# A change to a kernel

A Trainium2 kernel in raw Bass. Each change is traced through the code before it is run; then its result is given, and at the end why.

## The inputs

From the reference program:

~~~python
D_MODEL = 1024
BATCH = 1
SEQ = 256
DEPTH = 2
DEC_BATCH = 8
DEC_SEQ = 1
PAST_LEN = 2048
PAGE_SIZE = 128
N_EVEN = (DEPTH + 1) // 2
N_ODD = DEPTH // 2
GLA_HEADS = 4
GLA_DV = D_MODEL // 2 // GLA_HEADS
GLA_DK = GLA_DV // 2
GLA_KW = GLA_HEADS * GLA_DK
GLA_VW = GLA_HEADS * GLA_DV
GLA_GATE_RANK = 16
GLA_TAU = 16.0
GLA_CHUNK = 16
CONV_CH = D_MODEL // 2
CONV_WIDTH = 31
IN0_SIZES = (GLA_KW, GLA_KW, GLA_VW, GLA_VW, GLA_GATE_RANK, 2 * CONV_CH)
IN0_WIDTH = sum(IN0_SIZES)
MIX0_WIDTH = GLA_VW + CONV_CH
POOL_WINDOWS = (2, 4, 8, 16)
POOL_GROUPS = len(POOL_WINDOWS)
POOL_GC = D_MODEL // POOL_GROUPS
POOL_BUF = max(POOL_WINDOWS) - 1
MOE_GROUPS = 4
MOE_EXPERTS = 4
MOE_TOPK = 2
MOE_FF = 512
ALPHA = (2 * DEPTH) ** 0.25
BETA = (8 * DEPTH) ** -0.25
LN_EPS = 1e-5
kernel_name = "hybrid_gla_conformer_pool_hmoe_step"
~~~

The reference program's inputs, by name, type and shape:

~~~text
x_prompt: float32 [1, 256, 1024]
x_sample: float32 [8, 1, 1024]
state_gla: float32 [1, 8, 4, 64, 128]
state_conv: float32 [1, 8, 30, 512]
state_pool: float32 [1, 8, 15, 1024]
c_prompt: float32 [1, 1024]
c_sample: float32 [8, 1024]
w_ada: float32 [2, 2, 1024, 3072]
b_ada: float32 [2, 2, 3072]
ln_g: float32 [2, 2, 1024]
ln_b: float32 [2, 2, 1024]
w_in_even: float32 [1, 1024, 2576]
w_a2: float32 [1, 16, 256]
b_a: float32 [1, 256]
gla_norm_g: float32 [1, 512]
conv_w: float32 [1, 31, 512]
conv_b: float32 [1, 512]
conv_ln_g: float32 [1, 512]
conv_ln_b: float32 [1, 512]
w_out_even: float32 [1, 1024, 1024]
w_grp_pool: float32 [1, 4, 256, 256]
pool_scale: float32 [1, 1024]
w_out_odd: float32 [1, 1024, 1024]
w_coarse: float32 [2, 1024, 4]
b_coarse: float32 [2, 4]
w_fine: float32 [2, 4, 1024, 4]
b_fine: float32 [2, 4, 4]
w_gate: float32 [2, 4, 4, 1024, 512]
w_up: float32 [2, 4, 4, 1024, 512]
w_down: float32 [2, 4, 4, 512, 1024]
~~~

## The kernel

This version passes the check below. Parts that the changes do not touch are left out, as marked.

~~~python
from contextlib import ExitStack
import numpy as np
import concourse.bass as bass
from concourse import mybir
F32 = mybir.dt.float32
I32 = mybir.dt.int32
BF16 = mybir.dt.bfloat16
ALU = mybir.AluOpType
ACT = mybir.ActivationFunctionType
AX_X = mybir.AxisListType.X
P = 128
D = 1024
# ... lines 13 to 15 left out
T = SEQ + NS
TT = 3
# ... lines 18 to 23 left out
EXPERTS = 16
FF = 512
KF = FF // P
C = 32
MAXCH = EXPERTS + (2 * T) // C + 1
STEPS = (T + C - 1) // C
# ... lines 30 to 36 left out
ADA_UNITS, ADA_FRONT = 6, 4
# ... lines 38 to 40 left out
K_ID, K_ONE, K_TRI = 0, 128, 256
# ... lines 42 to 44 left out
K_BASE = K_SLOT + C
# ... lines 46 to 60 left out
def load_plan():
    plan = [(("ada", i), i) for i in range(4)]
    plan += [(("in", n), s) for n, s in (("qk", 4), ("ug", 5), ("ua", 0), ("v", 1), ("g", 2))]
    plan += [(("ada", 4), 3), (("ada", 5), 4), (("out0", 0), 5), (("out0", 1), 0)]
    plan += [(("ada", 6 + i), s) for i, s in enumerate((1, 2, 3, 4))]
    plan += [(("ada", 12), 1), ((0, 1, 0), 6), (("ada", 13), 2), (("ada", 10), 5), (("ada", 11), 0), ((0, 1, 1), 7),
             (("ada", 14), 3), ((0, 0, 0), 4), ((0, 0, 1), 5), ((0, 1, 2), 8), ((0, 0, 2), 0)]
    plan += [((0, e, i), SETS[0][e % 3][i]) for e in range(2, EXPERTS) for i in range(3)]
    plan += [(("ada", 15), 1), (("ada", 16), 2), (("ada", 17), 3), (("out1", 0), 4), (("out1", 1), 5), (("ada", 18), 0),
             (("ada", 19), 1), (("ada", 20), 2), (("ada", 21), 3), ((1, 0, 0), 6), ((1, 0, 1), 7), (("ada", 22), 4),
             (("ada", 23), 5), ((1, 1, 0), 0), ((1, 1, 1), 1), ((1, 1, 2), 2), ((1, 0, 2), 8)]
# ... lines 72 to 80 left out
def shape_constants():
# ... lines 82 to 91 left out
    for q in range(4):
        k[C * q:C * (q + 1), K_TOKENS + SEQ + NS * q:K_TOKENS + SEQ + NS * (q + 1)] = SEQ + 1 + np.arange(NS)
    k[:, K_TOKENS + SEQ:K_TOKENS + SEQ + 4 * NS][k[:, K_TOKENS + SEQ:K_TOKENS + SEQ + 4 * NS] == 0] = -1.0
    k[:, K_SLOT:K_SLOT + C] = np.arange(C) - C
    k[:, K_BASE:K_BASE + MAXCH + 2] = C * np.arange(MAXCH + 2)
    k[:, K_NCH] = -1.0
    k[:, K_NCH + 1:K_NCH + STEPS] = C * np.arange(1, STEPS)
# ... lines 99 to 128 left out
def build(nc, I, O):
    with ExitStack() as ctx:
# ... lines 131 to 141 left out
        ada = sb("ada", [P, 4, 24, 9])
        cT = sb("cT", [P, KD * 9 + 23])
        ada_rows = sb("ada_rows", [P, 2, 2 * P])
# ... lines 145 to 152 left out
        acc, t2, h = (big[:, a:a + KD * T].rearrange("p (k t) -> p k t", k=KD)
# ... lines 154 to 172 left out
        hf, t1f, t2f, af = (b[:, :, :].rearrange("p k t -> p (k t)") for b in (h, t1, t2, acc))
# ... lines 174 to 191 left out
        rstd4 = la[:, 0, :]
# ... lines 193 to 212 left out
        both = part(2 * TT * C).rearrange("p (i t c) -> p i t c", i=2, t=TT)
        pk = part(TT * C).rearrange("p (t c) -> p t c", t=TT)
        NCH = MAXCH + 1
        hot_r = t1f[:, 0:2 * TT * C].rearrange("p (i t c) -> p i t c", i=2, t=TT)
# ... lines 217 to 241 left out
        tab = [sb(f"chunk_table{l}", [P, EXPERTS + 1], I32) for l in range(2)]
        bounds = [sb(f"expert_bounds{l}", [P, 6], I32) for l in range(2)]
        onef = sb("onef", [P, EXPERTS])
        epsb = sb("epsb", [P, 1])
        rowsA = t2f[:, 0:3 * P].rearrange("p (a n) -> p a n", a=3)
        ident = con[:, K_ID:K_ID + P]
        ones = con[:, K_ONE:K_ONE + P]
        tri = con[:, K_TRI:K_TRI + P]
# ... lines 250 to 256 stand in the diff
        POOLED = bank[6][:, 0:KD * NS]
        LN_SUM, LN_VAR = [bank[i][:, 0:T] for i in (4, 0, 0, 0)], [bank[i][:, 0:T] for i in (5, 1, 1, 1)]
        GU, HT, TABS = bank[0][:, 0:2 * P], bank[0][:, 2 * P:3 * P], bank[0][:, 3 * P:4 * P]
        GATH, Y, TURN = bank[1][:, 0:2 * P], bank[1][:, 2 * P:4 * P], bank[7][:, 0:2 * P]
        SUM = [bank[2 + i // 2][:, SEQ * (i % 2):SEQ * (i % 2 + 1)] for i in range(KD)]
        SAMPLES, SAMPLES_T = bank[6][:, 0:DK], bank[6][:, P:2 * P]
        MEAN_PART, VAR_PART = ([bank[i][:, 0:T] for i in n] for n in ((5, 0, 1, 0), (0, 4, 4, 4)))
        LOGITS, LOGITS_S = [bank[i][0:20, 0:SEQ] for i in (0, 4)], [bank[i][0:20, 0:NS] for i in (1, 5)]
        ACT_TILES = 6
        GROUPS = (3, 0, 1, 2)
        GROUP_TILES = [2 * g + c for g in GROUPS for c in range(2)]
# ... lines 268 to 277 left out
        def E(name):
            if name not in ev:
                ev[name] = sem(name)
            return ev[name]
        def unit_free(eng, name):
            for n in last_held(name):
                if n[0] == "ada":
# ... lines 285 to 301 left out
        def ada_slice(i):
            s, n = divmod(i, ADA_UNITS)
            return ksplit(I["w_ada"][s // 2, s % 2][:, FF * n:FF * (n + 1)])
        def unit_source(name):
            kind, n = name
            if kind == "ada":
# ... lines 308 to 351 left out
        def _(sp):
# ... lines 353 to 380 left out
            for name in ORDER[:ORDER.index(("ada", 12)) + 1]:
# ... lines 382 to 386 left out
            sp.wait_ge(E("out0_src"), HEADS)
            sp.wait_ge(E("cn_silu"), CC)
            fill_expert(0, 1, 0)
            for i in (13, 10, 11):
                unit_free(sp, ("ada", i))
                fill(("ada", i))
            sp.wait_ge(E("out0_done"), KD)
            fill_expert(0, 1, 1)
            unit_free(sp, ("ada", 14))
            fill(("ada", 14))
# ... lines 397 to 408 left out
            for i in range(3):
                sp.wait_ge(M[0]["gu_done" if i < 2 else "down_done"], chunks14)
                fill(("ada", 15 + i))
# ... lines 412 to 416 left out
            fill(("ada", 18))
            for i in range(19, 22):
                unit_free(sp, ("ada", i))
                fill(("ada", i))
# ... lines 421 to 423 left out
            for i in range(22, 24):
                unit_free(sp, ("ada", i))
                fill(("ada", i))
# ... lines 427 to 436 left out
        def _(pe):
            mm, tr = nc.tensor.matmul, nc.tensor.transpose
            pending = []
            def ada_unit(i, columns=True):
                if i == 0:
                    pe.wait_ge(E("cT_ready"), 1)
                if i >= 1:
                    pe.wait_ge(E("ada_rows_copied"), i)
                unit_ready(pe, ("ada", i))
                w = slot(("ada", i), KD)
# ... lines 447 to 453 stand in the diff
                    ada_columns()
                pending.append(i)
            def ada_columns():
                if not pending:
                    return
                i = pending.pop(0)
                s, n = divmod(i, ADA_UNITS)
                taken = [p[:2] for p in PIECES].index((s, n)) if (s, n) in [p[:2] for p in PIECES] else 0
                if taken:
# ... lines 463 to 469 stand in the diff
                n = len(src)
                for i in range(n):
                    last = mm(dst, ones, src[i], start=(i == 0), stop=(i == n - 1))
                last.then_inc(E(name), 1)
            def partial_sums(dst, src, tiles, first):
                for q, m in enumerate(tiles):
                    last = mm(dst[C * q:C * (q + 1), :], ones[:, 0:C], src[:, m, :], start=first is not False, stop=not first,
                              tile_position=(0, C * q))
                return last
            def spread_sum(n, dst, name):
                pe.wait_ge(E("ln_part_copied"), n)
                mm(dst, ones, ln_part[:, :], start=True, stop=True).then_inc(E(name), 1)
# ... lines 482 to 493 left out
            def layer_norm_var(idx):
                for half in range(2):
                    pe.wait_ge(E("ln_sq"), 4 * idx + 2 * half + 2)
                    last = partial_sums(VAR_PART[idx], t2, range(4 * half, 4 * half + 4), not half)
                last.then_inc(E("ln_part_done"), 1)
            def layer_norm_spread(idx):
                spread_sum(2 * idx + 2, LN_VAR[idx], "ln_var")
            def token_major(use, src):
                for t in range(TT):
                    n = min(P, T - t * P)
                    for hf in range(2):
                        b = bank[2 * t + hf]
                        for m in range(4):
                            last = tr(b[0:n, P * m:P * (m + 1)], src[:, 4 * hf + m, t * P:t * P + n], ident)
                        last.then_inc(E("tm_tr"), 1)
            def token_major_out():
                for hf in range(2):
                    pe.wait_ge(E("ln_h"), 3 * ACT_TILES + 4 * hf + 4)
                    for t in range(TT):
                        n = min(P, T - t * P)
                        b = bank[2 + 3 * hf + t]
                        for m in range(4):
                            last = tr(b[0:n, P * m:P * (m + 1)], x[:, 4 * hf + m, t * P:t * P + n], ident)
                        last.then_inc(E("tm_tr"), 1)
            def routing(l):
                for k in range(KD):
                    if k == ACT_TILES:
                        pe.wait_ge(E("h_samples"), 2 * l + 1)
                        for i in range(KD):
                            last = mm(LOGITS_S[l], wr[:, l, i, :], h[:, i, SEQ:T], start=(i == 0), stop=(i == KD - 1))
                        last.then_inc(E("route_logits"), 1)
                    h_ready(pe, 2 * l, k)
                    last = mm(LOGITS[l][:, 0:SEQ], wr[:, l, k, :], h[:, k, 0:SEQ], start=(k == 0), stop=(k == KD - 1))
                last.then_inc(E("route_logits"), 1)
                pe.wait_ge(E("route_lg"), 2 * l + 2)
                for t in range(TT):
                    last = tr(ROUTE[:, 20 * t:20 * t + 20], lgt[:, P * t:P * (t + 1)], ident[0:20, 0:20])
                last.then_inc(E("route_logits"), 1)
            def ranks(l):
                pe.wait_ge(E("route_mask"), l + 1)
                flat = mask4.rearrange("p t n -> p (t n)")
                mm(RANKS, tri, flat, start=True, stop=False)
                for t in range(1, TT + 1):
                    last = mm(RANKS[:, EXPERTS * t:], ones, flat[:, 0:EXPERTS * (TT + 1 - t)], start=False, stop=(t == TT))
                last.then_inc(E("route_ranks"), 1)
            def moe(l):
                m = M[l]
                def gather(n):
                    pe.wait_ge(m["picked"], n)
                    for t in range(TT):
                        for q in range(4):
                            last = mm(GATH[C * q:C * (q + 1), :], pk[:, t, :], htm[:, t, 2 * P * q:2 * P * (q + 1)],
                                      start=(t == 0), stop=(t == TT - 1), tile_position=(0, C * q))
# ... lines 547 to 552 left out
                def tables():
                    pe.wait_ge(m["hots_ready"], l + 1)
                    for n in range(2 * TT):
                        i, t = divmod(n, TT)
                        for q in range(4):
                            last = mm(TABS[C * q:C * (q + 1), 0:2 * NCH], hot_r[:, i, t, :],
                                      hot_c[:, i, t].rearrange("p b c -> p (b c)"), start=(n == 0),
                                      stop=(n == 2 * TT - 1), tile_position=(0, C * q))
                    last.then_inc(m["tabs_done"], 1)
                def gate_up(wgu, ks):
                    for k in ks:
                        for q in range(4):
                            c0 = FF * k + P * q
                            last = mm(GU[C * q:C * (q + 1), :].rearrange("p (a n) -> p a n", a=2),
                                      hgc[:, P * (k % 2) + C * (k // 2):P * (k % 2) + C * (k // 2 + 1)],
                                      wgu[:, :, c0:c0 + P], start=(k == 0), stop=(k == KD - 1),
                                      tile_position=(0, C * q))
                    return last
                def down(wd):
                    for q in range(4):
                        for dq in range(4):
                            last = mm(Y[C * dq:C * (dq + 1), :], hidt[:, C * q:C * (q + 1)],
                                      wd[:, q, 2 * P * dq:2 * P * (dq + 1)], start=(q == 0), stop=(q == 3),
                                      tile_position=(0, C * dq))
                    last.then_inc(m["down_done"], 1)
                def clear_sums(*which):
                    nothing, finite = ysb.bitcast(BF16), con[:, 0:2 * P].bitcast(BF16)
                    for b in which:
                        n = 2 * NS * 4 if b == 6 else 2 * SEQ
                        mm(bank[b][:, 0:n], nothing[:, 0:P], finite[:, 0:n], start=True, stop=False)
                def sample_sums(n, final=False):
                    pe.wait_ge(m["scat_ready"], n)
                    pe.wait_ge(m["y_copied"], n)
                    for q in range(4):
                        mm(SAMPLES[C * q:C * (q + 1), :], sct[:, SEQ:], ysb[:, DK * q:DK * (q + 1)], start=False, stop=final,
                           tile_position=(0, C * q))
                def scatter(n, final=False):
                    for b in range(2):
                        for dq in range(4):
                            r = slice(C * dq, C * (dq + 1))
                            last = mm(SUM[2 * dq + b], ysb[r, P * b:P * (b + 1)], sct[r, 0:SEQ], start=False, stop=final and b == 1,
                                      tile_position=(C * dq, 0))
                    last.then_inc(m["scattered"], 1)
                pe.wait_ge(E("tm_a"), 2 * TT * (l + 1))
                pe.wait_ge(m["zeroed"], l + 1)
# ... lines 598 to 605 stand in the diff
                    pe.sem_inc(m[n], 1)
                pe.wait_ge(m["table_ready"], l + 1)
                pe.wait_ge(m["bounds_ready"], l + 1)
                def expert(j, lo, hi, both_filled, filled):
                    s = SETS[l][j]
                    wgu, wd = (ring, late)[s[0] >= RING][:, s[0] % RING:s[0] % RING + 2], slot((l, j, 2), KF)
                    with pe.Fori(lo, hi) as g:
                        g1, g2 = pe.snap(g + 1), pe.snap(g + 2)
# ... lines 614 to 646 left out
            ada_unit(0)
# ... lines 648 to 660 left out
            for i in range(1, ADA_FRONT):
                ada_unit(i)
            ada_columns()
            def z_tile(i):
# ... lines 665 to 668 left out
                if name == "alr":
                    pe.wait_ge(s_small, 16 * N_SMALL)
                    for k in range(KD):
                        pe.wait_ge(E("h0_ready"), k + 1)
                        last = mm(o[0:16, 0:T], walr[:, k, :], h[:, k, :], start=(k == 0), stop=(k == KD - 1))
                elif name == "la":
                    z_free(pe, 0)
                    last = mm(o[:, 0:T], wa2[0:16, P * n:P * (n + 1)], alr[0:16, :], start=True, stop=True)
                else:
# ... lines 678 to 680 left out
                    for k in range(KD):
                        last = mm(o[:, 0:T], w[:, k, P * n:P * (n + 1)], h[:, k, :],
                                  start=(k == 0), stop=(k == KD - 1))
                last.then_inc(E("z_done"), 1)
            def level(s):
# ... lines 686 to 691 left out
                for hd in range(HEADS):
                    o, r = bank[2 * (s % 2) + hd % 2], slice(DK * (hd % 2), DK * (hd % 2 + 1))
                    for tt in range(n):
                        tq = tt if s <= LEVELS else 1
                        c0 = P * (n * (hd // 2) + tt)
                        last = mm(o[:, c0:c0 + P], ks[r, hd // 2, P * tt:P * (tt + 1)],
                                  qs[r, hd // 2, P * tq:P * (tq + 1)], start=True, stop=True)
# ... lines 699 to 708 left out
            for tt in range(2):
                for hd in range(HEADS):
                    last = tr(bank[2 + tt][:, P * hd:P * (hd + 1)], v_[:, hd, P * tt:P * (tt + 1)], ident)
                last.then_inc(E("attention_step"), 1)
            for hd in range(HEADS):
                last = tr(bank[7][0:NS, P * hd:P * (hd + 1)], v_[:, hd, SEQ:T], ident)
# ... lines 715 to 717 left out
            for c in range(CC):
                for i in range(2):
                    last = mm(bank[4][:, NS * c:NS * (c + 1)], conv_prod[0:4 * HIST, i, P * c:P * (c + 1)],
# ... lines 721 to 725 left out
            def spread_v(i):
                if i >= 2:
                    pe.wait_ge(E("vb_taken"), i - 1)
                for bb in range(2):
                    b = 2 * i + bb
                    for r in range(2):
                        last = mm(bank[2 + i % 2][DK * r:DK * (r + 1), SEQ * bb:SEQ * (bb + 1)].rearrange(
# ... lines 733 to 738 left out
            for hd in range(HEADS):
                o = bank[hd // 2][:, SEQ * (hd % 2):SEQ * (hd % 2 + 1)]
                mm(o.rearrange("p (b t) -> p b t", b=2), vtm[:, 0, P * hd:P * (hd + 1)], att[:, hd, 0:3:2, :],
                   start=True, stop=False)
                last = mm(o[:, P:SEQ], vtm[:, 1, P * hd:P * (hd + 1)], att[:, hd, 1, :], start=False, stop=True)
# ... lines 744 to 757 left out
            for hd in range(HEADS):
                r = slice(DK * (hd % 2), DK * (hd % 2 + 1))
                for tt in range(2):
                    last = mm(GFIN[r, DV * (hd // 2):DV * (hd // 2 + 1)], kltm[:, 2 * (hd // 2) + tt, r],
                              vtm[:, tt, P * hd:P * (hd + 1)], start=(tt == 0), stop=(tt == 1))
            last.then_inc(E("attention_step"), 1)
            pe.wait_ge(E("o_copied"), 2)
            for i in range(2):
                last = mm(bank[(1, 7)[i]][:, :], ones, t1[:, 2 * i:2 * i + 2, 0:SEQ], start=True, stop=True)
            ada_unit(4)
            pe.wait_ge(E("state_new"), 1)
            for a in range(2):
                for b in range(NS):
                    for hd in (2 * a, 2 * a + 1):
                        r = slice(DK * (hd % 2), DK * (hd % 2 + 1))
                        last = mm(bank[2 + hd % 2][:, NS * a + b:NS * a + b + 1], state[r, b, DV * a:DV * (a + 1)],
                                  q_[r, a, SEQ + b:SEQ + b + 1], start=True, stop=True)
            last.then_inc(E("attention_step"), 1)
            ada_unit(5, False)
            pe.wait_ge(E("os_copied"), 2)
            mm(bank[5][:, 0:HEADS * NS], ones, t1[:, 0:4, SEQ:T], start=True, stop=True).then_inc(E("norm_sums"), 1)
# ... lines 779 to 782 left out
            mm(bank[3][:, 0:T], ones, ln_part[:, :], start=True, stop=True).then_inc(E("norm_sums"), 1)
            pe.wait_ge(E("norm_sq"), 1)
            partial_sums(bank[0][:, 0:T], t2, range(HEADS), None).then_inc(E("norm_sums"), 1)
            pe.wait_ge(E("norm_sq"), 3)
            partial_sums(bank[4][:, 0:T], t2[:, CC:], range(CC), None).then_inc(E("norm_sums"), 1)
            ada_columns()
            pe.wait_ge(E("cn_part_copied"), 2)
            mm(bank[4][:, 0:T], ones, ln_part[:, :], start=True, stop=True).then_inc(E("norm_sums"), 1)
            ada_columns()
            ada_unit(6)
            pe.wait_ge(E("on_rec"), 1)
            for hd in range(HEADS):
# ... lines 795 to 802 stand in the diff
                        pe.wait_ge(E(name + "_taken"), m - 3)
                    if m % 4 == 0:
                        unit_ready(pe, (name, m // 4))
                    w = slot((name, m // 4), KD)
                    for i, k in enumerate(order):
                        if m == 0:
                            pe.wait_ge(*src_ready(i))
                        last = mm(bank[b0 + m % 4][:, 0:T], w[:, k, P * (m % 4):P * (m % 4 + 1)], src[:, k, :],
                                  start=(i == 0), stop=(i == KD - 1))
                    last.then_inc(E(name + "_done"), 1)
                    if m == 5:
                        layer_norm_sum(idx, 0)
                    if m in units:
# ... lines 816 to 837 stand in the diff
            moe(0)
# ... lines 839 to 846 stand in the diff
                last = mm(POOLED[:, NS * k:NS * (k + 1)], pbuf[0:NS * PBUF, P * k:P * (k + 1)],
                          con[0:NS * PBUF, K_SELP + NS * (k // 2):K_SELP + NS * (k // 2 + 1)], start=True, stop=True)
            last.then_inc(E("pool_hist_done"), 1)
            ada_unit(16)
            h_ready(pe, 1, ACT_TILES - 1)
            h_ready(pe, 1, KD - 1)
            pe.wait_ge(E("h_samples"), 2)
            for k in range(KD):
                last = tr(bank[k // 4][0:PBUF + NS, P * (k % 4):P * (k % 4 + 1)], h[:, k, SEQ - PBUF:T], ident)
            last.then_inc(E("pool_rows_tr"), 1)
            ada_unit(17)
            for i, m in enumerate(GROUP_TILES):
                g, hf = m // 2, m % 2
# ... lines 860 to 862 left out
                for c in range(2):
                    last = mm(bank[4 + i % 4][:, 0:T], wgrp[:, g, c, P * hf:P * (hf + 1)], t1[:, 2 * g + c, :],
                              start=(c == 0), stop=(c == 1))
                last.then_inc(E("grp_done"), 1)
            ada_columns()
            pe.wait_ge(E("prow_copied"), 2)
            pe.wait_ge(E("grp_copied"), 5)
            projection("out1", 2, t2, 4, lambda i: (E("grp_copied"), i + 1), GROUP_TILES, {3: 18, 5: 19})
# ... lines 871 to 876 stand in the diff
            pe.wait_ge(E("logits_zeroed"), 2)
# ... lines 878 to 888 stand in the diff
            layer_norm_var(3)
            layer_norm_spread(3)
            token_major_out()
        @block.scalar
        def _(act):
            fn = nc.scalar.activation
            A = Steps(act, act_n)
            def copy(dst, src, signal=None, scale=1.0):
                return A(fn(dst, src, ACT.Copy, scale=scale), signal)
            def ada_unit(i):
# ... lines 899 to 905 stand in the diff
            act.wait_ge(E("htm_zeroed"), 1)
            act.dma_start(htm[0:NS, 2, :], I["x_sample"][:, 0, :]).then_inc(s_x, 16)
            for _, r, c, src in VEC_ROWS:
                act.dma_start(rowsA[r:r + src.shape[0], c, :], src).then_inc(s_rows, 16)
            ada_unit(0)
            for k in range(KD):
                act.wait_ge(E("opening_tr"), k + 3)
                copy(x[:, k, :], bank[k % 4][:, 0:T], E("x_copied"), scale=ALPHA)
            for i in range(1, ADA_FRONT):
                ada_unit(i)
            def z_tile(i):
# ... lines 917 to 919 left out
                if name == "alr":
                    copy(alr[0:16, :], b[0:16, 0:T], E("z_copied_a"))
                elif name == "qk" and n < 2:
                    copy(q_[:, n, :], b[:, 0:T], E("z_copied_a"), scale=DK ** -0.5)
                elif name == "qk":
                    copy(k_[:, n - 2, :], b[:, 0:T], E("z_copied_a"))
                elif name == "ug":
                    A(fn(sg[:, n, :], b[:, 0:T], ACT.Sigmoid), E("z_copied_a"))
                elif name == "v":
                    copy(v_[:, n, :], b[:, 0:T], E("z_copied_a"))
# ... lines 930 to 947 left out
            def taps(n0, n1):
                for n in range(n0, n1):
# ... lines 950 to 973 left out
            for tt in range(2):
                act.wait_ge(*attended(f"v_tr{tt}"))
                copy(vtm[:, tt, :], bank[2 + tt][:, :], E("vtm_copied"))
            act.wait_ge(*attended("vs_tr"))
            copy(vstm[0:NS, :], bank[7][0:NS, :], E("vs_copied"))
# ... lines 979 to 983 left out
            for i in range(2):
                copy(t1[:, 2 * i:2 * i + 2, 0:SEQ], bank[i][:, :].rearrange("p (a t) -> p a t", a=2), E("o_copied"))
            act.wait_ge(*attended("kl_tr"))
            copy(kltm, bank[7][:, :].rearrange("p (a n) -> p a n", a=4), E("kl_copied"))
            taps(55, NSHARED)
            act.wait_ge(*attended("conv_rows_tr"))
            copy(conv_rows[0:HIST + NS, :], bank[5][0:HIST + NS, :], E("conv_rows_copied"))
            act.wait_ge(*attended("gfin_done"))
            copy(gfin, GFIN.rearrange("p (a n) -> p a n", a=2), E("gfin_copied"))
            ada_unit(4)
            act.wait_ge(*attended("os_done"))
            for r in range(2):
                copy(t1[:, r:4:2, SEQ:T], bank[2 + r][:, 0:2 * NS].rearrange("p (a t) -> p a t", a=2), E("os_copied"))
            ada_unit(5)
# ... lines 998 to 1003 left out
            copy(ln_part[:, :], bank[3][:, 0:T], E("cn_part_copied"))
            act.wait_ge(E("norm_c"), 1)
            A(fn(t2[:, 0:4, :], t1[:, 0:4, :], ACT.Square), E("norm_sq"))
            for p in range(2):
                act.wait_ge(E("norm_c"), p + 2)
                c = slice(4 + 2 * p, 6 + 2 * p)
                A(fn(t2[:, c, :], t1[:, c, :], ACT.Square), E("norm_sq"))
            act.wait_ge(E("norm_sums"), 4)
            A(fn(rstd4, bank[0][:, 0:T], ACT.Sqrt, scale=1.0 / DV, bias=epsb[:, 0:1]), E("norm_std"))
            act.wait_ge(E("norm_sums"), 5)
# ... lines 1014 to 1027 stand in the diff
                copy(ln_part[:, :], MEAN_PART[idx], E("ln_part_copied"))
# ... lines 1029 to 1036 stand in the diff
                A(fn(stat[:, :], LN_VAR[idx], ACT.Sqrt, scale=1.0 / (C * D), bias=epsb[:, 0:1]), E("ln_std"))
                for i in units[1:]:
                    ada_unit(i)
                if idx < 3:
                    act.wait_ge(E("modulation"), idx + 1)
                for m in range(KD if idx == 3 else ACT_TILES):
                    act.wait_ge(E("ln_n"), 4 * idx + m // 2 + 1)
                    if idx == 3:
                        A(fn(x[:, m, :], t1[:, m, :], ACT.Identity, scale=ln_gain(idx, m), bias=ln_bias(idx, m)), E("ln_h"))
                    else:
                        A(fn(h[:, m, 0:SEQ], t1[:, m, 0:SEQ], ACT.Identity, scale=ada[:, s, KD + m, 0:1],
                             bias=ada[:, s, m, 0:1]), E("ln_h"))
                if idx == 1:
                    act.wait_ge(E("ln_n"), 4 * idx + 4)
                    ada_unit(16)
                    for i, m in enumerate(GROUP_TILES):
                        A(fn(x[:, m, :], t1[:, m, :], ACT.Identity, scale=ln_scaled[:, 0, KD + m:KD + m + 1],
                             bias=ln_scaled[:, 1, KD + m:KD + m + 1]), E("x_copied"))
                        if i == 3:
                            ada_unit(17)
            def token_major(use, dst, t):
                n = min(P, T - t * P)
                for hf in range(2):
                    act.wait_ge(E("tm_tr"), 6 * use + 2 * t + hf + 1)
                    copy(dst[0:n, t, :].rearrange("p (k m i) -> p m k i", k=KD, m=KD)[:, 4 * hf:4 * (hf + 1)],
                         bank[2 * t + hf][0:n, :].rearrange("p (m i k) -> p m k i", m=4, k=KD), E("tm_a"))
# ... lines 1063 to 1069 left out
            def moe(l):
                m = M[l]
                act.wait_ge(m["gathered"], 1)
                copy(gath, GATH, m["gath_copied"])
                act.wait_ge(m["turned"], 1)
                copy(hgc, TURN, m["chunk_ready"])
# ... lines 1076 to 1090 left out
            def route(l, units):
                routing_logits(l)
                token_major(l, htm, 0)
                routing_exp(l, 1)
                token_major(l, htm, 1)
                routing_exp(l, 2)
                if l:
                    act.wait_ge(E("mix0_stored"), 2)
                token_major(l, htm, 2)
                for i in units:
# ... lines 1101 to 1107 stand in the diff
            act.wait_ge(E("pool_rows_tr"), 1)
            for i in range(2):
                copy(prow[0:PBUF + NS, 512 * i:512 * (i + 1)], bank[i][0:PBUF + NS, :], E("prow_copied"))
            for i, m in enumerate(GROUP_TILES):
                act.wait_ge(E("grp_done"), i + 1)
                A(fn(t2[:, m, :], bank[4 + i % 4][:, 0:T], ACT.Identity, scale=vec[:, V_PS + m:V_PS + m + 1]),
                  E("grp_copied"))
            ada_unit(18)
            ada_unit(19)
            warm_up(ACT.Sqrt)
            layer_norm(2, (20, 21))
            route(1, (22, 23))
# ... lines 1120 to 1122 left out
            for t in range(TT):
                n = min(P, T - t * P)
                act.wait_ge(E("tm_tr"), 12 + t + 1)
                copy(outb[0:n, t, 0:512], bank[2 + t][0:n, :], E("tm_a"))
        @block.vector
        def _(dve):
            v = nc.vector
            S = Steps(dve, dve_n)
            def tt(out, a, b, op, signal=None):
                return S(v.tensor_tensor(out, a, b, op), signal)
            def ts(out, a, s1, s2, op0, op1, signal=None):
                return S(v.tensor_scalar(out, a, s1, s2, op0, op1), signal)
            def stt(out, a, s, b, op0, op1, signal=None):
                return S(v.scalar_tensor_tensor(out=out, in0=a, scalar=s, in1=b, op0=op0, op1=op1), signal)
# ... lines 1137 to 1147 left out
            S(v.memset(cT[:, 9 * KD:], 0.0))
            S.sync()
            both = ident.rearrange("p (k h w) -> p k h w", k=2, h=2)[:, :, :, 0:9]
            tt(fold, both[:, 0], both[:, 1], ALU.add)
            S(v.tensor_copy(cT[:, 0:9 * KD], bank[5][:, 0:9 * KD]), E("cT_ready"))
            dve.wait_ge(E("opening_tr"), 2)
            S(v.tensor_copy(vec[:, :], bank[4][:, 0:V_ALL]))
            S.sync()
            for i, c0 in enumerate((V_LNG, V_LNB)):
                one_op(ln_scaled[:, i, :], vec[:, c0:c0 + 3 * KD], ALPHA, ALU.mult)
            def ada_copy(s, first):
# ... lines 1159 to 1166 stand in the diff
                    one_op(ada[:, s, 2 * KD:, :], ada[:, s, 2 * KD:, :], 1.0, ALU.add)
                elif n1 == 4 * ADA_FRONT:
                    ts(ada[:, s, KD:2 * KD, :], ada[:, s, KD:2 * KD, :], 1.0, 1.0 / ALPHA, ALU.add, ALU.mult)
            def fold_norm(s):
                g, b = (ln_scaled[:, i, KD * (s - 1):KD * s].unsqueeze(2).broadcast_to([P, KD, 9]) for i in range(2))
                shift, scale, spare = (ada[:, s, KD * i:KD * (i + 1), :] for i in range(3))
                S.sync()
                tt(spare, scale, b, ALU.mult)
# ... lines 1175 to 1177 left out
            def modulate0():
                S.sync()
                tt(h[:, :, SEQ:T], x[:, :, SEQ:T], ada[:, 0, KD:2 * KD, 1:9], ALU.mult)
                S.sync()
                tt(h[:, :, SEQ:T], h[:, :, SEQ:T], ada[:, 0, 0:KD, 1:9], ALU.add)
                for k in range(KD):
                    ts(h[:, k, 0:SEQ], x[:, k, 0:SEQ], ada[:, 0, KD + k, 0:1], ada[:, 0, k, 0:1], ALU.mult, ALU.add,
                       E("h0_ready"))
            def projected(name, s, b0):
                S.sync()
                for m in range(KD):
                    dve.wait_ge(E(name + "_done"), m + 1)
                    src = bank[b0 + m % 4][:, 0:T]
                    tt(stat[:, NS * m:NS * (m + 1)], src[:, SEQ:T], ada[:, s, 2 * KD + m, 1:9], ALU.mult)
                    stt(t1[:, m, 0:SEQ], src[:, 0:SEQ], ada[:, s, 2 * KD + m, 0:1], x[:, m, 0:SEQ], ALU.mult, ALU.add,
# ... lines 1193 to 1200 left out
            def layer_norm(idx):
                dve.wait_ge(E("ln_sum"), idx + 1)
                for p in range(4):
                    stt(t1[:, 2 * p:2 * p + 2, :], LN_SUM[idx].unsqueeze(1).broadcast_to([P, 2, T]), -1.0 / (C * D),
                        (t1, x)[idx % 2][:, 2 * p:2 * p + 2, :], ALU.mult, ALU.add, E("ln_c"))
                def modulation():
                    ada_copy(idx + 1, 3 if idx == 1 else 0)
# ... lines 1208 to 1222 left out
                tt(h[:, :, SEQ:T], t1[:, :, SEQ:T], ada[:, s, KD:2 * KD, 1:9], ALU.mult)
                S.sync()
                tt(h[:, :, SEQ:T], h[:, :, SEQ:T], ada[:, s, 0:KD, 1:9], ALU.add, E("h_samples"))
                for k in range(ACT_TILES, KD):
                    ts(h[:, k, 0:SEQ], t1[:, k, 0:SEQ], ada[:, s, KD + k, 0:1], ada[:, s, k, 0:1], ALU.mult, ALU.add,
# ... lines 1228 to 1233 left out
            ada_copy(0, 0)
# ... lines 1235 to 1244 left out
            stt(la, la, 0.0, la2, ALU.min, ALU.subtract)
# ... lines 1246 to 1297 left out
            def taps(i0, i1):
                for c, j in tap_order[i0:i1]:
# ... lines 1300 to 1302 left out
                    else:
                        dve.wait_ge(*newest[c])
                        stt(t1[:, 4 + c, 0:SEQ], glu[:, c, j:j + SEQ], tap(j, c), t1[:, 4 + c, 0:SEQ], ALU.mult, ALU.add,
# ... lines 1306 to 1359 left out
            for i in range(2):
                stt(t1[:, 2 * i:2 * i + 2, 0:SEQ], bank[(1, 7)[i]][:, :].rearrange("p (a t) -> p a t", a=2), -1.0 / DV,
                    t1[:, 2 * i:2 * i + 2, 0:SEQ], ALU.mult, ALU.add)
            stt(t1[:, 0:4, SEQ:T], bank[5][:, 0:HEADS * NS].rearrange("p (a t) -> p a t", a=4), -1.0 / DV,
                t1[:, 0:4, SEQ:T], ALU.mult, ALU.add, E("norm_c"))
            dve.wait_ge(E("norm_sums"), 3)
            for p in range(2):
                c = slice(4 + 2 * p, 6 + 2 * p)
                stt(t1[:, c, :], bank[3][:, 0:T].unsqueeze(1).broadcast_to([P, 2, T]), -1.0 / (C * FF), t1[:, c, :],
# ... lines 1369 to 1371 left out
            tt(acc[:, 0:4, :], t1[:, 0:4, :], g_, ALU.mult)
            dve.wait_ge(E("norm_std"), 1)
            S(v.reciprocal(rstd4, rstd4), E("on_rec"))
            dve.wait_ge(E("norm_std"), 2)
            S(v.reciprocal(stat[:, :], stat[:, :]))
            S.sync()
            for p in range(2):
                c = slice(4 + 2 * p, 6 + 2 * p)
                tt(t1[:, c, :], t1[:, c, :], stat[:, :].unsqueeze(1).broadcast_to([P, 2, T]), ALU.mult, E("cn_hat"))
            dve.wait_ge(E("on_spread"), 1)
            for hd in range(HEADS):
                stt(acc[:, hd, :], bank[hd][:, 0:T], 1.0 / C, acc[:, hd, :], ALU.mult, ALU.mult, E("out0_src"))
            ada_copy(0, 4)
            projected("out0", 0, 0)
            dve.wait_ge(E("mix0_stored"), 1)
            clear_chunk(0)
            layer_norm(0)
            def token_major(use, dst):
                for t in range(TT):
                    n = min(P, T - t * P)
                    dve.wait_ge(E("tm_tr"), 6 * use + t + 4)
                    S(v.tensor_copy(dst[0:n, t, 512:1024], bank[5 + t][0:n, :]), E("tm_d"))
            def first_of(out, eq, top):
# ... lines 1395 to 1400 left out
            def routing(l):
# ... lines 1402 to 1431 left out
                stt(f2, b1, -FAR, d2, ALU.mult, ALU.add)
# ... lines 1433 to 1435 left out
                tt(eq, f2, wide(m2), ALU.is_equal)
                first_of(b2, eq, top)
                S.sync()
                for i, b in enumerate((b1, b2)):
                    tt(pick[i].rearrange("p t (g e) -> p t g e", g=4), wide_grp,
                       b.unsqueeze(2).broadcast_to([P, TT, 4, 4]), ALU.mult)
                S.sync()
                tt(mask, pick[0], pick[1], ALU.add)
# ... lines 1444 to 1450 stand in the diff
                S.sync()
                tt(num, num, e2, ALU.mult)
                dve.wait_ge(E("route_ranks"), l + 1)
                ranks, count = RANKS[:, 0:TT * EXPERTS].rearrange("p (t n) -> p t n", t=TT), RANKS[:, TT * EXPERTS:]
                wide4 = lambda ap, n: ap.unsqueeze(1).unsqueeze(1).broadcast_to([P, 2, TT, n])
                tt(over, count.unsqueeze(2).broadcast_to([P, EXPERTS, STEPS]),
                   con[:, K_NCH:K_NCH + STEPS].unsqueeze(1).broadcast_to([P, EXPERTS, STEPS]), ALU.is_gt)
# ... lines 1458 to 1464 left out
                stt(rank2, cbase.unsqueeze(1).broadcast_to([P, TT, EXPERTS]), float(C), ranks, ALU.mult, ALU.add)
# ... lines 1466 to 1478 left out
                stt(pslot, psum_c, -float(C), pslot, ALU.mult, ALU.add)
                S.sync()
                tt(hot_r, wide4(con[:, K_SLOT:K_SLOT + C], C), pslot.unsqueeze(3).broadcast_to([P, 2, TT, C]),
# ... lines 1482 to 1495 left out
                                  AX_X, ALU.add))
                S(v.memset(tabf[:, 0:1], 0.0))
                S(v.memset(tabf[:, EXPERTS + 1:], 0.0))
                S(v.tensor_copy(tabf[:, 1:EXPERTS + 1], incl))
                S.sync()
                S(v.tensor_copy(tab[l][:, :], tabf[:, 0:EXPERTS + 1]), M[l]["table_ready"])
                tt(hot_c[:, :, :, 0, :], hot_b,
# ... lines 1503 to 1508 stand in the diff
                S.sync()
                stt(packed[:, 0], tabf[:, 3:19:3], 262144.0, packed[:, 1], ALU.mult, ALU.add)
                S.sync()
                S(v.tensor_copy(bounds[l][:, :], packed[:, 0]), M[l]["bounds_ready"])
            def moe(l):
                m = M[l]
                s = 2 * l + 1
                gate = ada[:, s, 2 * KD:, :]
# ... lines 1517 to 1532 left out
                for i in range(KD):
                    if i == 4:
                        dve.wait_ge(m["samples_turned"], l + 1)
                        for hf in range(2):
                            r = slice(DK * hf, DK * (hf + 1))
                            view = lambda ap: ap.rearrange("p (q r) b -> p r q b", r=2)
                            tt(view(raw[r]), SAMPLES_T[r].rearrange("p (r h q b) -> p h r q b", r=2, h=2, q=4)[:, hf],
                               view(gate[r, :, 1:9]), ALU.mult)
                        S.sync()
# ... lines 1542 to 1548 stand in the diff
            layer_norm(1)
            dve.wait_ge(E("pool_hist_done"), 1)
            dve.wait_ge(E("h_samples"), 2)
            tt(psmp, h[:, :, SEQ:T], POOLED.rearrange("p (k b) -> p k b", k=KD), ALU.add)
            for n, g in enumerate(GROUPS):
                c, w = slice(2 * g, 2 * g + 2), WINDOWS[g]
                h_ready(dve, 1, 2 * g + 1)
                S(v.tensor_copy(pb[:, c, 16:17], h[:, c, 0:1]))
                tt(pb[:, c, 17:PW], h[:, c, 1:SEQ], h[:, c, 0:SEQ - 1], ALU.add)
                src, dst = pb, pa
                for i in range(1, g + 1):
                    S.sync()
                    tt(dst[:, c, 16:PW], src[:, c, 16:PW], src[:, c, 16 - 2 ** i:PW - 2 ** i], ALU.add)
                    src, dst = dst, src
                S.sync()
                rc = con[:, K_RCNT + RAMP * g:K_RCNT + RAMP * (g + 1)].unsqueeze(1).broadcast_to([P, 2, RAMP])
                tt(src[:, c, 16:16 + RAMP], src[:, c, 16:16 + RAMP], rc, ALU.mult)
                dve.wait_ge(E("x_copied"), KD + 2 * n + 2)
                S.sync()
                stt(t1[:, c, 0:SEQ], src[:, c, 16:PW], 1.0 / w, h[:, c, 0:SEQ], ALU.mult, ALU.subtract)
                stt(t1[:, c, SEQ:T], psmp[:, c, :], 1.0 / w, h[:, c, SEQ:T], ALU.mult, ALU.subtract, E("pooled"))
            ada_copy(2, 4)
# ... lines 1571 to 1578 left out
        def _(pool):
            v = nc.gpsimd
            B = Steps(pool, pool_n)
            def store(dst, src):
                stores[0] += 1
                pool.dma_start(dst, src).then_inc(s_out, 16)
# ... lines 1585 to 1638 left out
            def moe(l):
# ... lines 1640 to 1643 left out
                def picks(g, g1):
                    v.tensor_tensor(flat, all_r, all_b[:, :, bass.ds(g, 1)].broadcast_to([P, 2 * TT, C]), ALU.mult)\
# ... lines 1646 to 1665 left out
            for t in range(TT):
                pool.wait_ge(E("tm_a"), 4 * TT + t + 1)
# ... lines 1668 to 1698 left out
~~~

## The check

Each version is built for the chip and then run in the instruction-level simulator with its race detector on. The run must end, and the outputs must be finite and agree with the reference within bounds. A version can fail by a data race, a semaphore race, a deadlock, NaN or inf, wrong values, a read of memory that it has not written, or a refusal by the build. The simulator fills memory that was never written with NaN and refuses most reads of bytes that still belong to an earlier tile.

## Change 1, to the kernel above

~~~diff
--- before.py
+++ after.py
@@ -250,7 +250,13 @@
         tokens = con[:, K_TOKENS:K_TOKENS + SEQ + 4 * NS]
         banks = ctx.enter_context(nc.psum_tensor("bank", [P, 8, 512], F32))
         bank = [banks[:, i, :] for i in range(8)]
-        ADA, ADA_ROWS = [bank[7]] * 2 + [bank[3]] * 2, [bank[6]] * 2 + [bank[2]] * 2
+        ASIDE = (12, 13, 14, 22, 23)
+        def ada_bank(i):
+            if i in ASIDE:
+                return bank[7][:, 2 * P:]
+            return bank[7 if i < 2 * ADA_UNITS else 3]
+        def ada_rows_bank(i):
+            return bank[6 if i <= 2 * ADA_UNITS or i == 22 else 2]
         fold = cT[:, 9 * KD:9 * KD + 18].rearrange("p (h w) -> p h w", h=2)
         GFIN, ROUTE = bank[0][:, 0:2 * DV], bank[6][:, 256:512]
         RANKS = bank[6][:, 320:384]
@@ -447,7 +453,7 @@
                 for k in range(KD):
                     for hf in range(2):
                         r = 64 * (k % 2) + 32 * hf
-                        last = mm(ADA_ROWS[i // ADA_UNITS][r:r + 32, 0:2 * P], cT[:, 9 * k:9 * k + 32], w[:, k, 2 * P * hf:2 * P * (hf + 1)],
+                        last = mm(ada_rows_bank(i)[r:r + 32, 0:2 * P], cT[:, 9 * k:9 * k + 32], w[:, k, 2 * P * hf:2 * P * (hf + 1)],
                                   start=(k < 2), stop=(k >= KD - 2), tile_position=(0, r))
                 last.then_inc(E("ada_units"), 1)
                 if columns:
@@ -463,7 +469,7 @@
                     pe.wait_ge(E("ada_copied"), taken)
                 pe.wait_ge(E("ada_rows_copied"), i + 1)
                 for b in range(2):
-                    o = ADA[s][:, 36 * n:36 * (n + 1)].rearrange("p (h b w) -> p b h w", h=2, b=2)[:, b]
+                    o = ada_bank(i)[:, 36 * n:36 * (n + 1)].rearrange("p (h b w) -> p b h w", h=2, b=2)[:, b]
                     last = mm(o, ada_rows[:, i % 2, P * b:P * (b + 1)], fold, start=True, stop=True)
                 last.then_inc(E("ada_tr"), 1)
             def column_sums(name, src, dst):
@@ -598,8 +604,8 @@
                 clear_sums(2, 4, 5)
                 gather(1)
                 tables()
+                pe.wait_ge(E("ada_copied"), (5, 9)[l])
                 turn(1)
-                pe.wait_ge(E("ada_copied"), (5, 9)[l])
                 clear_sums(6, 3)
                 pe.wait_ge(m["tabs_copied"], l + 1)
                 for n in ("y_copied", "scat_ready"):
@@ -795,8 +801,6 @@
                 r = slice(C * hd, C * (hd + 1))
                 last = mm(bank[hd][:, 0:T], ones[r, :], rstd4[r, :], start=True, stop=True, tile_position=(C * hd, 0))
             last.then_inc(E("on_spread"), 1)
-            ada_columns()
-            ada_unit(7)
             def projection(name, idx, src, b0, src_ready, order, units):
                 for m in range(KD):
                     if m >= 4:
@@ -816,22 +820,22 @@
                         ada_unit(units[m])
                 layer_norm_sum(idx, 1)
             projection("out0", 0, acc, 0, lambda i: (E("cn_silu"), i + 1) if i < CC else (E("out0_src"), i - CC + 1),
-                       (4, 5, 6, 7, 0, 1, 2, 3), {1: 8})
+                       (4, 5, 6, 7, 0, 1, 2, 3), {1: 7, 3: 8})
             layer_norm_mean(0)
             ada_unit(9)
+            layer_norm_var(0)
             ada_columns()
-            layer_norm_var(0)
             layer_norm_spread(0)
             ada_unit(10)
+            ada_unit(11)
             pe.wait_ge(s_mix1, 16 * N_ROUTE)
             pe.wait_ge(E("logits_zeroed"), 1)
             routing(0)
             token_major(0, h)
             pe.wait_ge(E("logits_taken"), 1)
-            ada_unit(11)
-            pe.wait_ge(E("tm_a"), 4)
             ada_unit(12)
             ranks(0)
+            pe.wait_ge(E("tm_a"), 3)
             ada_unit(13)
             ada_unit(14)
             ada_columns()
@@ -839,8 +843,8 @@
             layer_norm_sum_x(1)
             layer_norm_mean(1)
             ada_unit(15)
+            layer_norm_var(1)
             ada_columns()
-            layer_norm_var(1)
             layer_norm_spread(1)
             pe.wait_ge(s_hist, 16 * N_HIST)
             for k in range(KD):
@@ -871,6 +875,7 @@
             layer_norm_mean(2)
             ada_unit(20)
             layer_norm_var(2)
+            ada_columns()
             layer_norm_spread(2)
             ada_unit(21)
             ada_columns()
@@ -878,11 +883,11 @@
             routing(1)
             token_major(1, h)
             pe.wait_ge(E("logits_taken"), 2)
-            pe.wait_ge(E("tm_a"), 4 * TT)
             ada_unit(22)
+            ranks(1)
+            pe.wait_ge(E("tm_a"), 2 * TT + 3)
             ada_unit(23)
             ada_columns()
-            ranks(1)
             moe(1)
             layer_norm_sum_x(3)
             layer_norm_mean(3)
@@ -899,7 +904,7 @@
                 act.wait_ge(E("ada_units"), i + 1)
                 if i >= 2:
                     act.wait_ge(E("ada_tr"), i - 1)
-                copy(ada_rows[:, i % 2, :], ADA_ROWS[i // ADA_UNITS][:, 0:2 * P], E("ada_rows_copied"))
+                copy(ada_rows[:, i % 2, :], ada_rows_bank(i)[:, 0:2 * P], E("ada_rows_copied"))
             act.dma_start(htm[:, 0:2, :], I["x_prompt"][0].rearrange("(t p) d -> p t d", p=P)).then_inc(s_x, 16)
             act.wait_ge(s_c, 32)
             A(fn(cs[0:9, 1, :], cs[0:9, 0, :], ACT.Sigmoid), E("c_sig"))
@@ -1014,14 +1019,13 @@
             copy(ln_part[:, :], bank[4][:, 0:T], E("cn_part_copied"))
             act.wait_ge(E("norm_sums"), 6)
             A(fn(stat[:, :], bank[4][:, 0:T], ACT.Sqrt, scale=1.0 / (C * FF), bias=epsb[:, 0:1]), E("norm_std"))
-            ada_unit(6)
             warm_up(ACT.Silu)
             for c in range(CC):
                 act.wait_ge(E("cn_hat"), c // 2 + 1)
                 A(fn(acc[:, 4 + c, :], t1[:, 4 + c, :], ACT.Silu, scale=vec[:, V_CLG + c:V_CLG + c + 1],
                      bias=vec[:, V_CLB + c:V_CLB + c + 1]), E("cn_silu"))
-            ada_unit(7)
-            ada_unit(8)
+            for i in range(6, 9):
+                ada_unit(i)
             def layer_norm(idx, units=()):
                 s = idx + 1
                 act.wait_ge(E("ln_part_done"), 2 * idx + 1)
@@ -1029,8 +1033,8 @@
                 for p in range(4):
                     act.wait_ge(E("ln_c"), 4 * idx + p + 1)
                     A(fn(t2[:, 2 * p:2 * p + 2, :], t1[:, 2 * p:2 * p + 2, :], ACT.Square), E("ln_sq"))
-                    if p == 1 and units:
-                        ada_unit(units[0])
+                for i in units[:1]:
+                    ada_unit(i)
                 act.wait_ge(E("ln_part_done"), 2 * idx + 2)
                 copy(ln_part[:, :], VAR_PART[idx], E("ln_part_copied"))
                 act.wait_ge(E("ln_var"), idx + 1)
@@ -1101,7 +1105,8 @@
                     ada_unit(i)
             warm_up(ACT.Sqrt)
             layer_norm(0, (9, 10))
-            route(0, (11, 12, 13, 14))
+            ada_unit(11)
+            route(0, (12, 13, 14))
             moe(0)
             warm_up(ACT.Sqrt)
             layer_norm(1, (15,))
@@ -1159,8 +1164,9 @@
                 _, n0, n1 = next(p for p in PIECES if p[:2] == (s, first))
                 dve.wait_ge(E("ada_tr"), ADA_UNITS * s + n1)
                 S.sync()
+                src = ada_bank(ADA_UNITS * s + n0)
                 n0, n1 = 4 * n0, 4 * n1
-                tt(ada[:, s, n0:n1, :], ADA[s][:, 9 * n0:9 * n1].rearrange("p (n w) -> p n w", w=9),
+                tt(ada[:, s, n0:n1, :], src[:, 9 * n0:9 * n1].rearrange("p (n w) -> p n w", w=9),
                    vec[:, 24 * s + n0:24 * s + n1].unsqueeze(2).broadcast_to([P, n1 - n0, 9]), ALU.add, E("ada_copied"))
                 S.sync()
                 if n1 == 4 * ADA_UNITS:
@@ -1444,7 +1450,8 @@
                 S.sync()
                 tt(mask, mask, con[:, K_VALID:K_VALID + TT].unsqueeze(2).broadcast_to([P, TT, EXPERTS]), ALU.mult,
                    E("route_mask"))
-                ada_copy(2 * l + 1, 4)
+                if l == 0:
+                    ada_copy(1, 4)
                 dve.wait_ge(E("route_e"), 2 * l + 2)
                 S(v.tensor_reduce(sm, e1, AX_X, ALU.add))
                 tt(num, b1, b2, ALU.add)
@@ -1503,6 +1510,7 @@
                    con[:, K_TOK:K_TOK + TT].unsqueeze(1).unsqueeze(3).broadcast_to([P, 2, TT, NCH]), ALU.mult)
                 tt(hot_c[:, :, :, 1, :], hot_b, wsel.rearrange("p (i t) -> p i t", i=2).unsqueeze(3).broadcast_to(
                     [P, 2, TT, NCH]), ALU.mult, M[l]["hots_ready"])
+                ada_copy(*((2, 0), (3, 4))[l])
                 stt(packed[:, 0], tabf[:, 1:17:3], 64.0, tabf[:, 0:16:3], ALU.mult, ALU.add)
                 S.sync()
                 stt(packed[:, 1], tabf[:, 2:18:3], 4096.0, packed[:, 0], ALU.mult, ALU.add)
@@ -1542,7 +1550,6 @@
                         tt(x[:, :, SEQ:T], x[:, :, SEQ:T], raw, ALU.add, E("ln_r"))
                     stt(x[:, i, 0:SEQ], SUM[i], gate[:, i, 0:1], x[:, i, 0:SEQ], ALU.mult, ALU.add, E("ln_r"))
             routing(0)
-            ada_copy(2, 0)
             moe(0)
             S(v.memset(pb[:, :, 0:16], 0.0))
             S(v.memset(pa[:, :, 0:16], 0.0))
~~~

### Trace

1. The diff in order.
- `ADA`/`ADA_ROWS` become functions. Columns of units 12, 13, 14, 22, 23 go to `bank[7][:, 256:]`, other units from 12 up to bank 3, the rest to bank 7. Rows of units 0 to 12 and 22 go to bank 6, the rest to bank 2.
- PE `ada_unit`, `ada_columns` use them.
- moe: the `ada_copied` (5, 9) wait moves before `turn(1)` (bank 7, columns 0:256).
- Front: one `ada_columns()` and `ada_unit(7)` leave; out0 units become {1: 7, 3: 8}.
- `layer_norm_var` moves before `ada_columns` (norms 0, 1); norm 2 gains an `ada_columns`.
- Unit 11 moves before `routing(0)`; `ranks` sits between units 12/13 and 22/23; the `tm_a` waits become 3 and 9.
- ACT: units 6 to 8 go after the Silus, the first norm unit after all squares, unit 11 before `route(0)`.
- DVE: `ada_copy(2, 0)` and `ada_copy(3, 4)` go after `hots_ready`; the source is `ada_bank`.

2. Column addresses. Each unit takes 36 columns at 36n. Units 12, 13, 14 have n = 0, 1, 2: 0 to 108. Units 22, 23 have n = 4, 5: 144 to 216. Both fit 256 columns. `ada_copy(2, 0)` waits `ada_tr` 12 + n1 and reads the bank of unit 12. `PIECES` is left out; the calls (2, 0), (2, 3), (2, 4) and the counts 5 and 9 fit a piece of units 12 to 14. Unit 15 and `ada_copy(2, 3)` both use bank 3. `ada_copy(3, 4)` reads the bank of unit 22, which units 22 and 23 wrote. Writer and reader agree.

3. The front. Can the reordered units deadlock? After `ada_unit(6)`, `pending` is [6]. In out0, m = 1 calls unit 7, which waits `ada_rows_copied` 7. ACT copies unit 6 after its Silus, which need `cn_hat` from DVE, and DVE does not need unit 7. Popping column 6 waits `ada_copied` 2, given by `ada_copy(0, 4)` before `projected`. Column 5 was popped by the second plain `ada_columns()`, so that copy has `ada_tr` 6. Unit 8 at m = 3 waits `ada_rows_copied` 8; ACT needs `ada_tr` 6 for unit 7, satisfied. No cycle.

4. Norm 0. PE issues unit 9 (pop 8), then var, which needs `ln_sq` 4. ACT makes the four squares, then copies unit 9, waiting `ada_units` 10 and `ada_tr` 8; both are met. PE then pops 9 after `ada_rows_copied` 10, giving `ada_tr` 10, which `ada_copy(1, 0)` needs. Unit 10 follows, copied before `ln_h`. Unit 11 waits `ada_rows_copied` 11 and pops 10, waiting `ada_copied` 3 from the modulation copy. The order is acyclic. Norm 1 has the same order with unit 15. In norm 2 unit 20 is copied after the squares, and its column pops after var, so neither side waits on a later step.

5. Unit 11 rows lie in bank 6, and `ROUTE` is bank 6, 256:512. Does the transpose into `ROUTE` overlap ACT's copy of unit 11? PE waits `route_lg` 2. ACT's `ada_unit(11)` precedes its `routing_logits`. That body is left out, but it stands after the copy; if it gives `route_lg`, the order holds.

6. `ada_copied` in moe. `turn(1)` writes bank 7, while DVE reads `bank[7][:, 256:]` in `ada_copy(2, 0)`. The wait for 5 is now ahead of `turn(1)`. DVE makes the copy after `hots_ready`, which PE's `tables()` awaits earlier, and `ada_tr` 15 was issued before moe. Layer 1: copy 9 needs `ada_tr` 24, given by the `ada_columns()` after unit 23. No cycle, and bank 7 is ordered.

7. Token-major banks. ACT copies bank 2t + hf in order, so `tm_a` 3 frees banks 0, 1, 2. Unit 13 writes rows into bank 2 after `tm_a` 3; unit 23 after 9 = 6 + 3. Columns 12 to 14 no longer touch bank 3. The smaller counts are enough.

8. Unit 12 and `ranks(0)`. Unit 12 now writes `bank[6][r:r+32, 0:256]`, at r = 0, 32, 64, 96, so all four quadrants. The opening wait `ada_rows_copied` 12 covers unit 11 only, and the pop is of column 11, which waits 12 again. Then `ranks(0)`: `pe.wait_ge(E("route_mask"), l + 1)` and `mm(RANKS, tri, flat, start=True, stop=False)`, with `RANKS = bank[6][:, 320:384]`, on all 128 partitions. What reads unit 12's rows? ACT, `copy(ada_rows[:, i % 2, :], ada_rows_bank(i)[:, 0:2 * P], ...)`, in `route` after `token_major(l, htm, 2)`, once `ada_units` reaches 13. Its completion takes `ada_rows_copied` to 13.

9. Does any wait put PE's ranks matmul after that copy? PE's next wait for `ada_rows_copied` 13 is at `ada_unit(13)`, after `ranks(0)`. `route_mask` comes from DVE arithmetic on the logits; its earlier lines are partly left out, but no printed DVE line waits on `ada_rows_copied`, and the copy of `ada_tr` comes after `route_mask`. In the other direction, ACT's copy waits `ada_units` 13 and `ada_tr` 11, neither raised by ranks. So the PE write at 320:384 and the ACT read at 0:256 of bank 6, same quadrants, are unordered.

10. Before the change, unit 12's rows went to bank 2, and its opening wait for `ada_rows_copied` 12 had retired unit 11's read of bank 6 before `ranks(0)`. That protection no longer covers the last row block in bank 6. The bytes are disjoint, so nothing is overwritten; the PSUM page of the Trainium skill, though, says a TensorE write and a ScalarE read of one bank and quadrant at once raise `PSUM_COLLISION`, disjoint columns included.

11. DVE then reads `RANKS` after `route_ranks`, which may also meet ACT's copy of the unit 12 rows in bank 6. The same page counts reads against reads as collisions.

12. Layer 1 repeats it: unit 22's rows are in bank 6, `ranks(1)` follows at once, and the wait for `ada_rows_copied` 23 is only in `ada_unit(23)`. The start flag itself does no harm: unit 12's group is closed and only bits are cleared.

13. Weighing. Addresses, counts and wait cycles hold in the traced places. What stays open is bank 6 between ACT's copy of the unit 12 (and 22) rows and PE's ranks matmuls, which no printed wait orders. A hidden wait may order them. The forecast is a PSUM bank conflict first met at `ranks(0)`.

Verdict before the run: it fails with a data race (chance of passing: 27 in 100).

### Result

The version failed with a data race.

~~~text
PsumBankConflict: PSUM bank conflict (core 0): DVE READ(bank) and the earlier PE WRITE(bank) both use PSUM bank 0, partitions 0-31, and nothing orders them: the earlier instruction is PE instruction #511 and engine DVE is only synchronized with PE instructions through #510.
Prior Instruction I-994 :  PE Matmult wait:S[cn_silu]>=1 out=[dt.float32@bank_set:[[4096, 128], [1, 264]]] in=[dt.float32@big_set+10208:[[15616, 128], [1, 264]], dt.float32@ring_set+22528:[[24576, 128], [1, 128]]] start_tensor_calc=True stop_tensor_calc=False tile_size=(128, 128) tile_position=(0, 0) 
Current Instruction I-3817 : DVE TensorScalarPtr wait:S[on_spread]>=1 out=[dt.float32@big_set+9152:[[15616, 128], [1, 264]]] in=[dt.float32@bank_set:[[4096, 128], [1, 264]], 0.03125, dt.float32@big_set+9152:[[15616, 128], [1, 264]]] op0=AluOpType.mult reverse0=False op1=AluOpType.mult reverse1=False apply_transpose=False is_tensor_scalar_addr=False is_scalar_tensor_tensor=True is_tensor_tensor_scan=False negate_second_output=False  update:S[out0_src]++1
~~~

## Trying a fix

The message names bank 0, partitions 0-31: DVE I-3817 (waits `on_spread` 1, writes with `out0_src`) reads `bank[0]`; earlier PE #511, I-994, the first out0 matmul, writes there after `cn_silu` 1. DVE is synchronized only through #510. Silu needs `cn_hat`, which DVE raises before that read. The deleted `ada_columns()` after `on_spread` popped unit 6 and, likely through `PIECES`, waited `ada_copied` 2, raised by `ada_copy(0, 4)` after the reads. A repair must hold tile m = 0 until DVE has read `bank[0]`: `out0_src` 1. Banks 1 to 3 are safe, since m = 0 itself awaits `out0_src` 4. Steps 8, 9 and 12 found another unordered pair in bank 6; waits for `ada_rows_copied` 13 and 23 before the ranks mend both.

~~~diff
--- before.py
+++ after.py
@@ -802,4 +802,5 @@
                 last = mm(bank[hd][:, 0:T], ones[r, :], rstd4[r, :], start=True, stop=True, tile_position=(C * hd, 0))
             last.then_inc(E("on_spread"), 1)
+            pe.wait_ge(E("out0_src"), 1)
             def projection(name, idx, src, b0, src_ready, order, units):
                 for m in range(KD):
@@ -835,4 +836,5 @@
             pe.wait_ge(E("logits_taken"), 1)
             ada_unit(12)
+            pe.wait_ge(E("ada_rows_copied"), 13)
             ranks(0)
             pe.wait_ge(E("tm_a"), 3)
@@ -885,4 +887,5 @@
             pe.wait_ge(E("logits_taken"), 2)
             ada_unit(22)
+            pe.wait_ge(E("ada_rows_copied"), 23)
             ranks(1)
             pe.wait_ge(E("tm_a"), 2 * TT + 3)
~~~

DVE raises `out0_src` 1 when its bank 0 read completes and needs only `on_spread` before it, so the first wait orders the pair without a cycle. ACT's copies of units 12 and 22 need token-major transposes and `ada_tr` 11 and 21, all issued before the new waits, so these end too. The risk is a further bank 6 or bank 7 order in left-out lines, such as which engine raises `logits_taken`; it leaves moderate doubt. Chance of passing: 76 in 100.

The patched version passed the check.

The run confirms that the three waits together pass; it was not run on a chip. The `out0_src` 1 wait cures the reported race; no run tested the bank 6 waits alone. Given up: tile m = 0's `cn_silu` matmuls before DVE's bank 0 read, and `ranks` beside ACT's row copy. "must hold tile m = 0" is too strong: a free bank for that spread would also serve. "needs only `on_spread`" omits `norm_std` 2. The account of ACT's copy of unit 22 omits its wait for `mix0_stored` 2, whose raiser is left out; before the change PE's wait for `tm_a` 12 already depended on it. The `PIECES` link was a guess.

## Why change 1 failed

The deciding rule is that an engine's reuse of a PSUM bank and quadrant must be ordered, directly or through a chain of waits, after the other engine's last read there. The spread and tile m = 0 share a bank, and the order (4, 5, 6, 7, 0, ...) puts the first wait for `out0_src` at the fifth matmul, too late.

Before the change, the removed `ada_columns()` gave that order as a side effect of guarding the column bank: all four spread reads precede `ada_copy(0, 4)`. The count 2 is inferred from the order of the `ada_copy` calls, as `PIECES` is left out.

A chip would be harmed (not run): DVE could read projection sums, and the PSUM page says a TensorE write and a VectorE access of one bank and quadrant at once raise `PSUM_COLLISION`.

The trace in hindsight. The forecast was right, but by a wrong cause: step 13 says "first met at `ranks(0)`", while the reported pair comes earlier, in out0 on bank 0. Step 13's "What stays open is bank 6" leaves that pair out. Step 3 held the deciding fact, "Popping column 6 waits `ada_copied` 2", but tested the reordered units only for deadlock, never for the order that the removed `ada_columns()` gave bank 0. Steps 8 to 12 describe a second conflict that the printed waits leave open; no run shows it. The patched version closes it with waits for `ada_rows_copied` 13 and 23 before `ranks`. Steps 2, 3, 4 and 6 rest in part on the left-out `PIECES`, step 5 on the left-out `routing_logits`.

To carry over. When a change removes an engine step between a PSUM write and the next reuse of that bank, list the waits inside the removed helper, and check that the first instruction reusing the bank and quadrant, not only a later one, is ordered after the reader, by its own wait or by an earlier one.
